# A change to a kernel

A Trainium2 kernel in raw Bass. Each change is traced through the code before it is run; then its result is given, and at the end why.

## The inputs

From the reference program:

~~~python
D_MODEL = 2048
BATCH = 1
SEQ = 256
DEPTH = 1
CHUNK = 64
Q_BLOCK = 128
ROPE_THETA = 10000.0
EPS = 1e-6
DA_HEADS = 8
DA_HEAD_DIM = 128
DA_V_DIM = 2 * DA_HEAD_DIM
DA_QK_WIDTH = DA_HEADS * 2 * DA_HEAD_DIM
DA_WIDTH = DA_HEADS * DA_V_DIM
RW_HEAD_DIM = 64
RW_HEADS = D_MODEL // RW_HEAD_DIM
RW_WIDTH = RW_HEADS * RW_HEAD_DIM
RW_DECAY_RANK = max(32, int(round(math.sqrt(D_MODEL) * 1.8 / 32)) * 32)
RW_AAA_RANK = max(32, int(round(math.sqrt(D_MODEL) * 1.8 / 32)) * 32)
RW_GATE_RANK = max(32, int(round(0.6 * D_MODEL ** 0.8 / 32)) * 32)
RW_GN_EPS = 1e-5 * RW_HEAD_DIM
RW_TOTAL = 3 * RW_WIDTH + RW_DECAY_RANK + RW_AAA_RANK + RW_GATE_RANK
D_FF = -(-8 * D_MODEL // (3 * 256)) * 256
OFF_DA_Q = 0
OFF_DA_K = OFF_DA_Q + DA_QK_WIDTH
OFF_DA_V = OFF_DA_K + DA_QK_WIDTH
OFF_RW = OFF_DA_V + DA_WIDTH
OFF_GATE = OFF_RW + RW_TOTAL
N_IN = OFF_GATE + 2 * D_MODEL
HEAD_DIM = 64
S5_CH = D_MODEL // 4
S5_GROUP = 16
S5_NG = S5_CH // S5_GROUP
S5_P = 64
NSA_KV = 4
def setup_inputs(seed=0):
    out = dict(first_inputs(seed))
    for name, value in second_inputs(seed + 1).items():
        if name != "x":
            out[name + "_2"] = value
    return out
def setup_inputs(seed=0):
    import zlib
    import numpy as np
    out = dict(_drawn_inputs(seed))
    spreads = {}
    factors = {'b_gate': 8.0,
     'rw_w_up': 4.356,
     'rw_k_k': 8.106,
     'rw_ln_b': 8.0,
     's5_lambda_re_2': 64.0,
     's5_lambda_im_2': 64.0,
     's5_log_dt_2': 64.0,
     's5_b_re_2': 64.0,
     's5_b_im_2': 64.0,
     's5_c_re_2': 64.0,
     's5_c_im_2': 64.0,
     's5_b_glu_2': 64.0,
     'nsa_cmp_pos_2': 35.389,
     'rel_bias_2': 6.234,
     'ffn_conv_b_2': 34.545,
     'ln_g_2': 8.275,
     'ln_b_2': 8.452}
    for name, (base, spread) in spreads.items():
        noise = np.random.default_rng([zlib.crc32(name.encode()), seed]).standard_normal(out[name].shape)
        drawn = base * np.exp(spread * noise) if base else spread * noise
        out[name] = __import__('jax').numpy.asarray(drawn.astype(out[name].dtype))
    for name, factor in factors.items():
        out[name] = (out[name] * factor).astype(out[name].dtype)
    return out
~~~

## The kernel

This version passes the check below. Parts that the changes do not touch are left out, as marked.

~~~python
import math
from contextlib import ExitStack
import numpy as np
import concourse.bass as bass
from concourse import mybir
F32 = mybir.dt.float32
ALU = mybir.AluOpType
ACT = mybir.ActivationFunctionType
AX = mybir.AxisListType
P = 128
D = 2048
T = 256
# ... lines 13 to 19 left out
RW_HEADS = 32
RW_TILES = RW_HEADS // 2
C = 64
NCH = T // C
# ... lines 24 to 54 left out
        slot += int(units * slots)
        bank += units
        store += units if name in STORED else 0
    return out, slot, store
# ... lines 59 to 70 stand in the diff
CONST_AT, _at = {}, 0
for _n, _w in CONSTS:
    CONST_AT[_n] = (_at, _at + _w)
    _at += _w
CONST_W = _at
# ... lines 76 to 79 left out
MISC_AT, _at = {}, 0
for _n, _w in MISC:
    MISC_AT[_n] = (_at, _at + _w)
    _at += _w
MISC_W = _at
def constants():
# ... lines 86 to 100 left out
    half = 64
    inv = np.float32(10000.0) ** (-np.arange(half, dtype=np.float32) / np.float32(half))
# ... lines 103 to 105 left out
    put("chunk_keep", (np.arange(T) % C != 0)[None, :].astype(np.float32))
# ... lines 107 to 112 left out
    kk, qq = i[:, None], np.arange(T)[None, :]
    put("past_mask", np.concatenate([kk < qq, (kk < qq)[:, 0:P]], 1))
# ... lines 115 to 118 left out
NSA_AT, _at = {}, 0
for _n, _w in NSA_CONSTS:
    NSA_AT[_n] = (_at, _at + _w)
    _at += _w
NSA_CONST_W = _at
# ... lines 124 to 142 left out
def build(nc, t_in, t_out):
    ctx = ExitStack()
    with ctx:
# ... lines 146 to 150 left out
        def sem(name):
            if name not in sems:
                sems[name] = ctx.enter_context(nc.semaphore(name))
            return sems[name]
# ... lines 155 to 159 left out
        arena = sb("arena", [P, ARENA])
        consts = sb("consts", [P, CONST_W])
        params = sb("params", [P, 16 * len(NORMS) + MISC_W])
        small = sb("small", [P, 64])
        psg = [ctx.enter_context(nc.psum_tensor(f"product_bank{i}", [P, 512], F32)) for i in range(4)]
        pm = [ctx.enter_context(nc.psum_tensor(f"mixer_bank{i}", [P, 512], F32)) for i in range(4)]
# ... lines 166 to 174 left out
        def carve(*widths, at=0):
            out = []
            for w in widths:
                out.append(arena[:, at:at + w])
                at += w
            assert at <= ARENA, at
            return out
        units = scratch("units", [N_STORED, P, 512])
        keep = scratch("rwkv_keep", [RW_TILES, P, KEEP_W])
        l_units = scratch("l_units", [P, C * C])
        m_units = scratch("m_units", [P, C * C])
        bias_rows = scratch("bias_rows", [16, 384])
        kc_dram = scratch("kc_dram", [4, C, 16])
# ... lines 188 to 230 left out
        def wait(eng, s, value):
            if not isinstance(value, int) or value > 0:
                eng.wait_ge(s, value)
        def products(pe, name, src, ready=None, count=1):
# ... lines 235 to 239 left out
            def unit(i, j):
# ... lines 241 to 243 left out
                for n in range(slots):
# ... lines 245 to 251 left out
                    for half in range(2):
                        for k in range(st.blocks):
                            kk = n * st.blocks + k
# ... lines 255 to 265 left out
        def quarters(pe, name, src, ready=None, count=1):
# ... lines 267 to 285 left out
        def unit_done(eng, st, i, j):
            slots, per_slot = int(max(1, st.slots)), max(1, int(1 / st.slots))
            eng.wait_ge(w_used, i * 4 * slots + st.slot + (j // per_slot + 1) * slots)
        def store_units(act, name):
            st = PLAN[name]
            def unit(i, j):
# ... lines 292 to 294 left out
                act.activation(ostage[:, o, :], psg[b][:, :], ACT.Copy).then_inc(bank_free[b], 1)
                act.wait_ge(bank_free[b], i + (st.bank + j) // 4 + 1)
                row = i * 4 + (st.store + j)
                act.dma_start(units[bass.ds(row, 1), :, :].rearrange("o p n -> p (o n)") if not isinstance(row, int)
                              else units[row, :, :], ostage[:, o, :]).then_inc(stored[o], 16)
            groups(act, st)(unit)
        def store_quarters(act, name):
            st = PLAN[name]
            for u in range(st.units):
# ... lines 304 to 309 left out
                act.activation(ostage[:, o, :], psg[b][:, :], ACT.Copy).then_inc(bank_free[b], 1)
# ... lines 311 to 313 left out
        def stage_stored(eng, name):
            st = PLAN[name]
            end = st.store + st.units
            for o in range(RING):
                wait(eng, stored[o], 16 * ((end - o + RING - 1) // RING))
        def load_inputs(pool):
# ... lines 320 to 322 left out
            pool.memset(small[:, 0:1], EPS)
            pool.memset(small[:, 1:2], DA_EPS)
            pool.memset(small[:, 2:3], GN_EPS)
            pool.memset(small[:, 3:4], LN_EPS)
            pool.memset(small[:, 4:5], math.pi / 2).then_inc(sem("small_set"), 1)
        eps_col = {EPS: 0, DA_EPS: 1, GN_EPS: 2}
        def norm_space():
            sq, r = carve(DB * T, T, at=11264)
            return sq.rearrange("p (b t) -> p b t", b=DB), r
        def bc_b(v):
            return v.unsqueeze(1).to_broadcast([P, DB, T])
        def bc_t(v):
            return v.unsqueeze(2).to_broadcast([P, DB, T])
        TURN = {n: k + 1 for k, n in enumerate(["mix_pre", "mix_post", "ffn_pre", "ffn_post", "norm1", "norm2", "norm3"])}
        def rms_act(act, tag, src, ready=None):
# ... lines 338 to 340 left out
            act.activation(sq, src, ACT.Square).then_inc(sem("norm_squares"), 1)
            act.wait_ge(sem("norm_sum"), TURN[tag])
            act.activation(r, pm[0][:, 0:T], ACT.Sqrt, bias=small[:, 0:1]).then_inc(sem("norm_root"), 1)
# ... lines 344 to 349 left out
        def rms_dve(dve, tag, src, gain, dst, add_to=None, done=None):
# ... lines 351 to 354 left out
            dve.tensor_tensor(dst, src, bc_b(r), ALU.mult)
            dve.drain()
            last = dve.tensor_tensor(dst, dst, bc_t(norm_param(gain)), ALU.mult)
            if add_to is not None:
                dve.drain()
                last = dve.tensor_tensor(add_to, add_to, dst, ALU.add)
            last.then_inc(sem(done), 1)
        def ln_act(act, n):
# ... lines 363 to 366 left out
            act.activation(r, pm[1][:, 0:T], ACT.Sqrt, bias=small[:, 3:4]).then_inc(sem("norm_root"), 1)
# ... lines 368 to 395 left out
        def into_y(act, name):
            st = PLAN[name]
            def unit(i, j):
                b = (st.bank + j) % 4
                unit_done(act, st, i, j)
                act.activation(yT[:, 2 * j:2 * j + 2, :], psg[b][:, :].rearrange("p (h t) -> p h t", h=2),
                               ACT.Copy).then_inc(bank_free[b], 1)
            for u in range(st.units):
# ... lines 404 to 419 stand in the diff
        def rw1_pool(pool):
            pool.memset(rwx[:, :, :, 0:1], 0.0).then_inc(sem("rw_prev_zero"), 1)
            stage_stored(pool, "lora")
            lo = PLAN["lora"].store
            pool.dma_start(arena[:, 4096:4096 + 512], units[lo, :, :]).then_inc(sem("lora_loaded"), 16)
            pool.dma_start(rw["gl"], units[lo + 1, :, :]).then_inc(sem("lora_loaded"), 16)
            for b in range(RW_TILES):
                s = b % 2
                if b >= 2:
                    pool.wait_ge(sem("rw1_tile_done"), b - 1)
                got = sem(f"rw1_in{s}")
                pool.dma_start(rwp[:, s, :], t_in["rw_pack"][b, :, :]).then_inc(got, 16)
                for c in range(3):
                    j = 16 * c + b
                    pool.dma_start(rwx[:, s, c, 1:257], rwkv_unit(j // 2)[:, (j % 2) * T:(j % 2) * T + T])\
                        .then_inc(got, 16)
# ... lines 436 to 442 stand in the diff
            dve.wait_ge(sem("params_loaded"), 16)
            for n, (buf, mu) in enumerate([(rw["wl"], "mu_wl"), (rw["al"], "mu_al"),
                                           (rw["gl"][:, 0:256], "mu_gl0"), (rw["gl"][:, 256:512], "mu_gl1")]):
# ... lines 446 to 448 left out
                dve.tensor_scalar(rw["d"][:, 0:1], buf[:, 0:1], -1.0, None, ALU.mult)
                dve.drain()
                last = dve.scalar_tensor_tensor(buf, rw["d"], misc(mu), buf, ALU.mult, ALU.add)
# ... lines 452 to 472 stand in the diff
                dve.tensor_scalar(rw["kp"], rw["a"], -1.0, pcol(s, "k_a"), ALU.add, ALU.mult)
                dve.drain()
                dve.tensor_tensor_scan(rw["cum"], const("chunk_keep"), rw["sg"], 0.0, ALU.mult, ALU.add)
                dve.scalar_tensor_tensor(rw["kp"], rw["kp"], 1.0, xk, ALU.add, ALU.mult)
                dve.drain()
                dve.tensor_tensor(rw["cumex"], rw["cum"], rw["sg"], ALU.subtract)
                dve.scalar_tensor_tensor(rw["rk"], xr, pcol(s, "r_k"), rw["kp"], ALU.mult, ALU.mult)\
                    .then_inc(sem("rw1_cum"), 1)
                dve.wait_ge(sem("rw1_norm"), b1)
                dve.tensor_scalar(rw["nrm"], rw["nrm"], 1e-12, None, ALU.max)
                dve.drain()
                dve.reciprocal(rw["nrm"], rw["nrm"])
                dve.drain()
                dve.tensor_tensor(rw["kk"], rw["kk"], rw["nrm"], ALU.mult)
# ... lines 487 to 514 stand in the diff
            act.activation(rw["gl"], rw["gl"], ACT.Sigmoid).then_inc(sem("lora_ready"), 1)
            def keep_tile(i, s):
                b1 = 2 * i + s + 1
# ... lines 518 to 547 stand in the diff
                act.wait_ge(sem("rw1_kk_sum"), b1)
                act.activation(rw["nrm"], pm[0][:, 0:256], ACT.Sqrt).then_inc(sem("rw1_norm"), 1)
                act.wait_ge(sem("rw1_cum"), b1)
                act.activation(rw["Pex"], rw["cumex"], ACT.Exp)
                act.activation(rw["Pin"], rw["cum"], ACT.Exp)
# ... lines 553 to 562 stand in the diff
                yield from tile(b // 2, b % 2)
        def rw1_pe(pe):
            pe.wait_ge(sem("lora_ready"), 1)
            def tile(i, s):
                b1 = 2 * i + s + 1
                pe.wait_ge(sem(f"rw1_in{s}"), 64 * i + 64)
                if not (isinstance(i, int) and i == 0 and s == 0):
                    pe.wait_ge(sem("rw1_rows"), b1 - 1)
                    pe.wait_ge(sem("rw1_tile_done"), b1 - 1)
                    pe.wait_ge(sem("rw1_bonus"), b1 - 1)
                pe.matmul(pm[3][:, 0:256], rwp[0:LORA, s, 0:P], rw["wl"][0:LORA, :], start=True, stop=True)
                pe.matmul(pm[3][:, 256:512], rwp[0:LORA, s, P:2 * P], rw["al"][0:LORA, :], start=True, stop=True)\
                    .then_inc(sem("rw1_lora_w"), 1)
                pe.matmul(pm[1][:, 0:256], rwp[:, s, 2 * P:3 * P], rw["gl"][:, 0:256], start=True, stop=False)
                pe.matmul(pm[1][:, 0:256], rwp[:, s, 3 * P:4 * P], rw["gl"][:, 256:512], start=False, stop=True)\
                    .then_inc(sem("rw1_lora_g"), 1)
                yield
                pe.wait_ge(sem("rw1_kk_sq"), b1)
                pe.matmul(pm[0][:, 0:256], const("head_ones"), rw["sq"], start=True, stop=True)\
                    .then_inc(sem("rw1_kk_sum"), 1)
                pe.wait_ge(sem("rw1_norm"), b1)
                pe.wait_ge(sem("rw1_cum"), b1)
                pe.matmul(pm[0][:, 256:512], const("head_ones"), rw["rk"], start=True, stop=True)\
# ... lines 586 to 592 stand in the diff
                            pe.wait_ge(sem("rw1_bonus"), b1)
                        out = pm[3][:, n * P:n * P + P] if n < 4 else pm[0][:, (n - 4) * P:(n - 4) * P + P]
                        mm = pe.transpose(out, src[:, half * P:half * P + P], const("identity"))
                mm.then_inc(sem("rw1_turned"), 1)
                for kind, src in enumerate([rw["Bt"], rw["Kt"]]):
                    for c in range(NCH):
                        for head in range(2):
# ... lines 600 to 606 stand in the diff
            for b in range(RW_TILES):
                yield from tile(b // 2, b % 2)
# ... lines 609 to 618 stand in the diff
            dve.drain()
            dve.memset(inv_M[:, 0:C * C:C + 1], 1.0)
            dve.wait_ge(sem("inv_in"), 16)
            dve.drain()
            for t in range(1, C):
                tmp = inv_tmp[:, 0:t * t].rearrange("p (c s) -> p c s", c=t)
                dve.tensor_tensor(tmp, M[:, 0:t, 0:t],
                                  L[:, 0:t, t:t + 1].rearrange("p s o -> p o s").to_broadcast([P, t, t]), ALU.mult)
                dve.drain()
                last = dve.reduce_sum(M[:, 0:t, t:t + 1], tmp, AX.X)
# ... lines 629 to 631 left out
        def inv_act(act):
            act.wait_ge(sem("inv_done"), 1)
            act.dma_start(m_units, inv_M).then_inc(sem("inv_stored"), 16)
        GT = 4
        r2_keep, r2_M, r2_X, r2_U, r2_S, r2_Y, r2_d, r2_sq = carve(
            GT * KEEP_W, GT * 256, 512, 512, 256, GT * 256, 512, 512, at=4096)
# ... lines 638 to 671 stand in the diff
                        for rows in (0, 1):
                            if rows:
                                pe.drain()
                            for r, quadrant, out, lhs, rhs in terms:
                                if r == rows:
                                    last = pe.matmul(out, lhs, rhs, start=quadrant not in seen, stop=True,
                                                     skip_group_check=True)
                                    seen.add(quadrant)
                        return last
                    terms = []
# ... lines 682 to 689 stand in the diff
                    for g, head in heads:
                        h, u = 2 * g + head, 2 * head + c // 2
                        mm = pe.matmul(pm[1][tb, h * 64:h * 64 + 64], r2m[tb, g, u, :],
                                       r2_X[tb, h * 64:h * 64 + 64], start=True, stop=True)
# ... lines 694 to 696 left out
                    for g, head in heads:
                        h, j = 2 * g + head, slice(64 * head, 64 * head + 64)
                        out = pm[3][j, g * 64:g * 64 + 64]
                        pe.matmul(out, row(0, g, head), r2_U[tb, h * 64:h * 64 + 64], start=True, stop=False)
                        mm = pe.matmul(out, row(1, g, head), row(2, g, head), start=False, stop=True)
                    mm.then_inc(sem("rw2_S_sum"), 1)
                    if k:
                        pe.wait_ge(sem("rw2_Y"), k)
                    terms = []
                    for g, head in heads:
# ... lines 707 to 715 stand in the diff
                    q = (GT // 2) * n + pair
                    pe.wait_ge(sem("rw2_Y"), NCH * (n + 1))
                    pe.matmul(pm[0][:, :], const("head_mean"), r2_Y[:, pair * 512:pair * 512 + 512], start=True, stop=True)\
# ... lines 719 to 723 left out
            for n in range(RW_TILES // GT):
                yield from group(n)
        def rw2_act(act):
            def group(n):
                for c in range(NCH):
                    k = NCH * n + c
                    tb = slice(64 * (c % 2), 64 * (c % 2) + 64)
                    act.wait_ge(sem("rw2_X_sum"), k + 1)
                    act.activation(r2_X[tb, :], pm[0][tb, :], ACT.Copy).then_inc(sem("rw2_X"), 1)
                    yield
                    act.wait_ge(sem("rw2_U_sum"), k + 1)
                    act.activation(r2_U[tb, :], pm[1][tb, :], ACT.Copy).then_inc(sem("rw2_U"), 1)
                    yield
                    act.wait_ge(sem("rw2_Y_sum"), k + 1)
                    if n and c == 0:
                        act.wait_ge(sem("rw2_group_done"), n)
                    act.activation(r2_Y.rearrange("p (g t) -> p g t", g=GT)[:, :, c * C:c * C + C],
                                   pm[2][:, 0:256].rearrange("p (g t) -> p g t", g=GT), ACT.Copy)\
                        .then_inc(sem("rw2_Y"), 1)
                    yield
                for pair in range(GT // 2):
                    q = (GT // 2) * n + pair
# ... lines 746 to 749 left out
                    act.activation(r2_sq, pm[1][:, :], ACT.Sqrt, bias=small[:, 2:3]).then_inc(sem("rw2_root"), 1)
                    yield
            for n in range(RW_TILES // GT):
# ... lines 753 to 759 stand in the diff
                for c in range(NCH):
                    k = NCH * n + c
                    dve.wait_ge(sem("rw2_S_sum"), k + 1)
                    if c == NCH - 1:
                        continue
                    S3 = r2_S.rearrange("p (g i) -> p g i", g=GT)
# ... lines 766 to 774 stand in the diff
                    dve.wait_ge(sem("rw2_mean"), q + 1)
                    if q:
                        dve.drain()
# ... lines 778 to 783 left out
                    for h in range(2):
                        g = 2 * pair + h
                        b = GT * n + g
                        d = r2_d[:, h * 256:h * 256 + 256]
# ... lines 788 to 796 stand in the diff
                yield from group(n)
        SB_AT, NSA_AT_HEAD, XA_AT = DA_HEADS, DA_HEADS + 8, DA_HEADS + 8 + 16
        NSA_SOFT_AT, XA_SOFT_AT = DA_HEADS, DA_HEADS + 16
        oaT = arena[:, 0:4096].rearrange("p (b t) -> p b t", b=DB)
        DA_AT = 12288
        (da_in, da_q, da_k, da_t, da_s, da_p, da_pt, da_sq, da_r, da_st) = carve(
            2 * 1536, 512, 512, 512, 768, 384, 384, 512, 256, 16, at=DA_AT)
        dain = da_in.rearrange("p (s c n) -> p s c n", s=2, c=3)
        LAM = small[:, 20:22]
        def da_pool(pool):
            stage_stored(pool, "v")
            for h in range(DA_HEADS):
                s = h % 2
# ... lines 810 to 816 stand in the diff
            pe.wait_ge(sem("lam_in"), 1)
            pe.wait_ge(sem("rw1_rows"), RW_TILES)
            pe.wait_ge(sem("rw1_tile_done"), RW_TILES)
            pe.matmul(pm[0][:, 0:2], const("ones"), da_st[:, 0:2], start=True, stop=True).then_inc(sem("lam_sum"), 1)
            pe.wait_ge(sem("lam_done"), 1)
            def head(i, s):
# ... lines 823 to 851 left out
                    .then_inc(sem("da_sq_sum"), 1)
                yield
                pe.wait_ge(sem("attn_head_done"), h1)
# ... lines 855 to 861 stand in the diff
            dve.drain()
            dve.tensor_scalar(LAM[:, 1:2], LAM[:, 0:1], -LAMBDA_INIT, None, ALU.add)
            dve.tensor_scalar(da_st[:, 14:16], misc("subln"), 1.0 - LAMBDA_INIT, None, ALU.mult)
            dve.drain().then_inc(sem("lam_done"), 1)
            def head(i, s):
# ... lines 867 to 869 left out
                two = lambda v: v.rearrange("p (m t) -> p m t", m=2)
                rep = lambda n: const(n).unsqueeze(1).to_broadcast([P, 2, T])
                dve.tensor_tensor(two(da_q), two(dain[:, s, 0, :]), rep("cos"), ALU.mult)
                dve.tensor_tensor(two(da_k), two(dain[:, s, 1, :]), rep("cos"), ALU.mult)
                dve.wait_ge(sem("da_rotated"), h1)
                dve.tensor_tensor(two(da_t), two(pm[0][:, :]), rep("sin"), ALU.mult)
                dve.tensor_tensor(two(da_sq), two(pm[1][:, :]), rep("sin"), ALU.mult)
# ... lines 877 to 881 left out
                S = da_s.rearrange("p (m n) -> p m n", m=2)
# ... lines 883 to 896 left out
                for qb, (a, z) in enumerate([(0, 256), (256, 384)]):
                    dve.tensor_scalar(da_t[:, a:z], S[:, 0, a:z], da_st[:, 8 + 2 * qb:9 + 2 * qb], None, ALU.mult)
                dve.drain()
                for qb, (a, z) in enumerate([(0, 256), (256, 384)]):
                    last = dve.scalar_tensor_tensor(da_p[:, a:z], S[:, 1, a:z], da_st[:, 12 + qb:13 + qb], da_t[:, a:z],
                                                    ALU.mult, ALU.add)
                last.then_inc(sem("attn_probs"), 1)
# ... lines 904 to 909 left out
                for e in range(2):
                    o = oaT[:, 2 * h + e, :] if isinstance(h, int) else \
                        arena[:, bass.ds(h * 512 + e * 256, 256)]
                    last = dve.scalar_tensor_tensor(o, pm[3][:, e * T:e * T + T], da_st[:, 14 + e:15 + e], da_r,
                                                    ALU.mult, ALU.mult)
                last.then_inc(sem("attn_head_done"), 1)
                yield
            for h in range(DA_HEADS):
                yield from head(h // 2, h % 2)
        def da_act(act):
            act.wait_ge(sem("lam_sum"), 1)
            act.activation(da_st[:, 2:4], pm[0][:, 0:2], ACT.Exp).then_inc(sem("lam_exp"), 1)
            def head(i, s):
# ... lines 923 to 925 left out
                S = da_s.rearrange("p (m n) -> p m n", m=2)
                for qb, (a, z) in enumerate([(0, 256), (256, 384)]):
# ... lines 928 to 934 left out
                act.activation(da_pt, pm[2][:, 0:384], ACT.Copy).then_inc(sem("attn_pt"), 1)
# ... lines 936 to 940 left out
                act.activation(da_r, pm[2][:, 0:256], ACT.Sqrt, scale=1.0 / 256, bias=small[:, 1:2])\
                    .then_inc(sem("da_root"), 1)
                yield
            for h in range(DA_HEADS):
                yield from head(h // 2, h % 2)
        gates = arena[:, 4096:4096 + 8192].rearrange("p (b t) -> p b t", b=32)
        mixT = hT[:, :, :]
        def gates_pool(pool):
            stage_stored(pool, "gates")
            pool.wait_ge(sem("rw2_group_done"), RW_TILES // GT)
# ... lines 951 to 954 left out
        def branch_a_act(act):
            st = PLAN["branch_a"]
            act.wait_ge(w_used, PLAN["gates"].slot + 16)
            for u in range(8):
# ... lines 959 to 963 left out
                act.activation(mixT[:, 2 * u:2 * u + 2, :], psg[b][:, :].rearrange("p (h t) -> p h t", h=2), ACT.Copy)\
# ... lines 965 to 967 left out
        def gates_dve(dve):
            b = params[:, 16 * NORMS.index("b_gate_a"):16 * NORMS.index("b_gate_a") + 32]
            for w in range(2):
                g = gates[:, 16 * w:16 * w + 16, :]
                dve.wait_ge(sem(f"gates_in{w}"), 128)
                dve.tensor_tensor(g, g, b[:, 16 * w:16 * w + 16].unsqueeze(2).to_broadcast([P, 16, T]), ALU.add)\
# ... lines 974 to 1009 left out
        def ffn_dve(dve):
            st = PLAN["ffn_in"]
            def unit(i, j):
# ... lines 1013 to 1015 left out
                dst = fT[:, u, :] if isinstance(u, int) else arena[:, bass.ds(u * T, T)]
# ... lines 1017 to 1073 left out
        def s5_dve(dve):
# ... lines 1075 to 1149 left out
            X = [s5_x[:, 256 * n:256 * n + 256] for n in range(8)]
# ... lines 1151 to 1155 left out
            for i in range(ST):
# ... lines 1157 to 1182 left out
                S = s5_t[:, 3072 + 512 * (i % 2):3072 + 512 * (i % 2) + 512]
# ... lines 1184 to 1197 left out
            for n in range(4):
                dve.wait_ge(sem("s5_glu"), n + 1)
                last = tt(hT[:, n, :], s5zT[:, n, :], s5yT[:, n, :], ALU.mult)
            last.then_inc(sem("s5_done"), 1)
            yield
        def s5_pe(pe):
# ... lines 1204 to 1212 left out
            def outputs(i):
# ... lines 1214 to 1217 left out
                S = s5_t[:, 3072 + 512 * (i % 2):3072 + 512 * (i % 2) + 512]
# ... lines 1219 to 1288 left out
        def sb_act(act):
            def output(h):
                r, b = slice(64 * (h % 2), 64 * (h % 2) + 64), h // 2
                act.wait_ge(sem("attn_out"), SB_AT + h + 1)
                act.activation(hT[r, 4 + b, :], pm[3][r, 0:256], ACT.Copy).then_inc(sem("attn_head_done"), 1)
# ... lines 1294 to 1333 left out
        at = 2048 + 2048 + 1024 + 2056 + 768 + 480 + 96 + NSA_CONST_W
# ... lines 1335 to 1350 left out
        def nsa_pool(pool):
# ... lines 1352 to 1358 left out
            for j in range(2):
                u = units[PLAN["nkc"].store + j, :, :]
                for par in range(2):
                    src = u[64 * par:64 * par + 64, :].rearrange("p (g t) -> p g t", g=2)
# ... lines 1363 to 1365 left out
                for par in range(2):
                    src = u[64 * par:64 * par + 64, :].rearrange("p (g t) -> p g t", g=2)
# ... lines 1368 to 1374 left out
            for h in range(NH):
                if h >= 2:
                    pool.wait_ge(sem("attn_scores"), NSA_AT_HEAD + h - 1)
                row = bias_rows[h, :]
# ... lines 1379 to 1460 left out
        def nsa_act(act):
# ... lines 1462 to 1488 left out
            for h in range(NH):
# ... lines 1490 to 1500 left out
                act.activation(hT[r, 8 + b, :], bank[0][r, 0:256], ACT.Copy).then_inc(sem("attn_head_done"), 1)
        def nsa_dve(dve):
# ... lines 1503 to 1513 left out
            for h in range(NH):
# ... lines 1515 to 1548 left out
                for qb in range(2):
                    v = n_cs[:, 16 * qb:16 * qb + 15]
                    last = dve.tensor_scalar(v, v, n_st[:, 28 + qb:29 + qb], None, ALU.mult)
                last.then_inc(sem("attn_probs"), 1)
# ... lines 1553 to 1555 left out
        def xa_pool(pool):
            stage_stored(pool, "xq")
            pool.wait_ge(sem("ln_done"), 1)
            for n in range(2):
                for dst, name in ((x_q, "xq"), (x_k, "mem_k"), (x_v, "mem_v")):
                    pool.dma_start(dst[:, 512 * n:512 * n + 512], units[PLAN[name].store + n, :, :]).then_inc(sem("xa_in"), 16)
# ... lines 1562 to 1581 left out
        def xa_act(act):
            sc = float(P) ** -0.5
            for h in range(XH):
# ... lines 1585 to 1590 left out
                act.activation(x_pt, pm[1][:, :], ACT.Copy).then_inc(sem("attn_pt"), 1)
                act.wait_ge(sem("attn_out"), XA_AT + h + 1)
                act.activation(xoT[:, h, :], pm[2][:, 0:T], ACT.Copy).then_inc(sem("attn_head_done"), 1)
        def xa_dve(dve):
            for h in range(XH):
# ... lines 1596 to 1602 left out
                for qb in range(2):
                    v = x_s[:, qb * T:qb * T + T]
                    last = dve.tensor_scalar(v, v, x_st[:, 4 + qb:5 + qb], None, ALU.mult)
                last.then_inc(sem("attn_probs"), 1)
# ... lines 1607 to 1632 left out
        def conv_dve(dve):
# ... lines 1634 to 1637 left out
            def unit(i, j):
# ... lines 1639 to 1643 left out
                U, V = cvu[:, j % 4, :, :], cvt[:, j % 2, :, :]
# ... lines 1645 to 1650 left out
                for h in range(2):
                    last = dve.scalar_tensor_tensor(V[:, h, :], U[:, h, 0:256], col(h, 0), V[:, h, :], ALU.mult, ALU.add)
# ... lines 1653 to 1655 left out
                dst = fT[:, u, :] if isinstance(u, int) else arena[:, bass.ds(u * T, T)]
# ... lines 1657 to 1788 left out
def slots_of(w, blocks, cols=256):
    rows, n = w.shape
# ... lines 1791 to 1847 left out
def lay_out(i):
# ... lines 1849 to 1863 left out
    mu = i["rw_mu"][0]
# ... lines 1865 to 1885 left out
    tiles = lambda w: w.reshape(w.shape[0], RW_TILES, P).transpose(1, 0, 2)
# ... lines 1887 to 1914 left out
~~~

## The check

Each version is built for the chip and then run in the instruction-level simulator with its race detector on. The run must end, and the outputs must be finite and agree with the reference within bounds. A version can fail by a data race, a semaphore race, a deadlock, NaN or inf, wrong values, a read of memory that it has not written, or a refusal by the build. The simulator fills memory that was never written with NaN and refuses most reads of bytes that still belong to an earlier tile. The race detector takes semaphore waits and drains, with what follows from them, as order. Queue order serves between TensorE's matmuls and transposes, except in the row-tile case below; on another engine it does not order a compute instruction's write after an earlier compute instruction's read, whatever the distance. It also counts as data races, when nothing orders them, two engines on one PSUM bank and 32-partition quadrant, reads included; two matmuls from different row tiles of one tiling mode into one bank and quadrant; and two Pool instructions in which different Q7 cores both read or both write the same 16 partitions, the cores being counted from each operand's start partition. A wait on an engine's compute instruction covers its earlier compute instructions. Most reads of SBUF or PSUM bytes last written under another tensor's name are refused, padding included.

## Change 1, to the kernel above

~~~diff
--- before.py
+++ after.py
@@ -59,12 +59,11 @@
 PLAN, N_SLOTS, N_STORED = plan()
 RW_PACK = ["mu_r", "mu_k", "mu_v", "w0", "a0", "k_k", "k_a", "r_k", "ln_w", "ln_b"]
 RW_PW = 4 * P + len(RW_PACK)
-KEEP = {"AR": 512, "rows": 768, "GK": 512, "GBR": 256, "bonus": 256, "g": 256, "PC": 4}
-KEEP_AT, _at = {}, 0
-for _n, _w in KEEP.items():
-    KEEP_AT[_n] = (_at, _at + _w)
-    _at += _w
-KEEP_W = _at
+HALF_AT = {"AR": 0, "rows": 256, "GK": 640, "GBR": 896}
+HALF_W = 1024
+KEEP_AT = {"bonus": (2 * HALF_W, 2 * HALF_W + T), "g": (2 * HALF_W + T, 2 * HALF_W + 2 * T),
+           "PC": (2 * HALF_W + 2 * T, 2 * HALF_W + 2 * T + NCH)}
+KEEP_W = KEEP_AT["PC"][1]
 CONSTS = [("identity", P), ("ones", P), ("ones_mean", P), ("head_ones", P), ("head_mean", P), ("rotate", P),
           ("cos", T), ("sin", T), ("chunk_keep", T), ("gram_mask", P), ("chunk_mask", 384),
           ("later", P), ("past_mask", 384)]
@@ -404,16 +403,22 @@
                 unit(0, u)
             act.drain().then_inc(sem("y_ready"), 1)
         rw = {}
-        (rw["wl"], rw["al"], rw["gl"], rw["pack"], rw["p"], rw["x"], rw["sg"], rw["a"], rw["g"], rw["kk"],
+        (rw["wl"], rw["al"], rw["gl"], rw["pack"], rw["p"], rw["x"], rw["sg"], rw["a"], rw["kk"],
          rw["sq"], rw["nrm"], rw["cum"], rw["cumex"], rw["Pex"], rw["Pin"], rw["Pinv"], rw["kka"], rw["Bt"],
-         rw["kp"], rw["Kt"], rw["AR"], rw["rk"], rw["bonus"], rw["rows"], rw["GB"], rw["GK"], rw["d"]) = carve(
-            256, 256, 512, 2 * RW_PW, 2 * 3 * 257, 768, 256, 256, 256, 256,
+         rw["kp"], rw["Kt"], rw["rk"], rw["d"], rw["keep1"], rw["L1"]) = carve(
+            256, 256, 512, 2 * RW_PW, 2 * 3 * 257, 768, 256, 256, 256,
             256, 256, 256, 256, 256, 256, 256, 256, 256,
-            256, 256, 512, 256, 256, 768, 512, 512, 256, at=4096)
+            256, 256, 256, 256, KEEP_W, 256, at=4096)
+        rw["keep0"], rw["L0"], rw["x1"] = carve(KEEP_W, 256, 768)
+        rw_keep = [rw["keep0"], rw["keep1"]]
+        rw_L = [rw["L0"], rw["L1"]]
+        rw_halves = [k[:, 0:2 * HALF_W].rearrange("p (h n) -> p h n", h=2) for k in rw_keep]
         rwp = rw["pack"].rearrange("p (s n) -> p s n", s=2)
         rwx = rw["p"].rearrange("p (s c n) -> p s c n", s=2, c=3)
-        PC_out = small[:, 8:12]
-        KEPT = 16 * 9
+        KEPT = 16 * 3
+        def all_kept(eng):
+            for s in range(2):
+                eng.wait_ge(sem(f"rw1_keeps{s}"), KEPT * RW_TILES // 2)
         def rwkv_unit(u):
             st = PLAN["rkv"]
             return units[st.store + u, :, :]
@@ -436,7 +441,7 @@
         def pcol(s, name):
             c = 4 * P + RW_PACK.index(name)
             return rwp[:, s, c:c + 1]
-        xr, xk, xv = (rw["x"][:, 256 * c:256 * c + 256] for c in range(3))
+        rw_x = [[x[:, 256 * c:256 * c + 256] for c in range(3)] for x in (rw["x"], rw["x1"])]
         def rw1_dve(dve):
             dve.wait_ge(sem("lora_loaded"), 32)
             dve.wait_ge(sem("consts_loaded"), 16)
@@ -452,21 +457,22 @@
             last.then_inc(sem("lora_mixed"), 1)
             dve.wait_ge(sem("rw_prev_zero"), 1)
             dve.wait_ge(sem("lora_ready"), 1)
-            def tile(i, s):
-                b1 = 2 * i + s + 1
-                dve.wait_ge(sem(f"rw1_in{s}"), 64 * i + 64)
-                if not (isinstance(i, int) and i == 0 and s == 0):
-                    dve.wait_ge(sem("rw1_keeps"), KEPT * (b1 - 1))
-                dx = rw["GB"]
-                for c, (x, mu) in enumerate([(xr, "mu_r"), (xk, "mu_k"), (xv, "mu_v")]):
-                    t = [rw["d"], rw["kka"], rw["kp"]][c]
+            def shift(b):
+                s = b % 2
+                dve.wait_ge(sem(f"rw1_in{s}"), 64 * (b // 2) + 64)
+                steps = list(zip(rw_x[s], ["mu_r", "mu_k", "mu_v"], [rw["d"], rw["kka"], rw["kp"]]))
+                for c, (x, mu, t) in enumerate(steps):
                     dve.tensor_tensor(t, rwx[:, s, c, 0:256], rwx[:, s, c, 1:257], ALU.subtract)
                 dve.drain()
-                for c, (x, mu) in enumerate([(xr, "mu_r"), (xk, "mu_k"), (xv, "mu_v")]):
-                    t = [rw["d"], rw["kka"], rw["kp"]][c]
-                    last = dve.scalar_tensor_tensor(x, t, pcol(s, mu), rwx[:, s, c, 1:257], ALU.mult, ALU.add)
-                dve.drain()
-                dve.tensor_scalar(rw["kk"], xk, pcol(s, "k_k"), None, ALU.mult).then_inc(sem("rw1_kk_raw"), 1)
+                for c, (x, mu, t) in enumerate(steps):
+                    dve.scalar_tensor_tensor(x, t, pcol(s, mu), rwx[:, s, c, 1:257], ALU.mult, ALU.add)
+                dve.drain()
+                dve.tensor_scalar(rw["kk"], rw_x[s][1], pcol(s, "k_k"), None, ALU.mult).then_inc(sem("rw1_kk_raw"), 1)
+            def tile(b, s):
+                b1 = b + 1
+                xr, xk, xv = rw_x[s]
+                if b >= 2:
+                    dve.wait_ge(sem(f"rw1_keeps{s}"), KEPT * (b // 2))
                 yield
                 dve.wait_ge(sem("rw1_sigmoids"), b1)
                 dve.tensor_scalar(rw["sg"], rw["sg"], -math.exp(-0.5), None, ALU.mult)
@@ -487,28 +493,39 @@
                 dve.drain()
                 dve.tensor_tensor(rw["kka"], rw["kk"], rw["a"], ALU.mult)
                 dve.wait_ge(sem("rw1_powers"), b1)
-                ar = rw["AR"].rearrange("p (c w t) -> p c w t", c=NCH, w=2)
-                v3 = lambda v: v.rearrange("p (c t) -> p c t", c=NCH)
-                dve.scalar_tensor_tensor(ar[:, :, 0, :], v3(rw["kk"]), -1.0, v3(rw["Pex"]), ALU.mult, ALU.mult)
-                dve.drain()
-                dve.tensor_tensor(ar[:, :, 1, :], v3(xr), v3(rw["Pin"]), ALU.mult)
+                halves = rw_halves[s]
+                for half in range(2):
+                    ar = halves[:, half, 0:256].rearrange("p (c w t) -> p c w t", c=2, w=2)
+                    of_half = lambda v: v[:, half * P:half * P + P].rearrange("p (c t) -> p c t", c=2)
+                    dve.scalar_tensor_tensor(ar[:, :, 0, :], of_half(rw["kk"]), -1.0, of_half(rw["Pex"]),
+                                             ALU.mult, ALU.mult)
+                    dve.tensor_tensor(ar[:, :, 1, :], of_half(xr), of_half(rw["Pin"]), ALU.mult)
                 dve.tensor_tensor(rw["Bt"], rw["kka"], rw["Pinv"], ALU.mult)
                 dve.tensor_tensor(rw["Kt"], rw["kp"], rw["Pinv"], ALU.mult)
-                dve.tensor_copy(PC_out, rw["Pin"][:, C - 1:T:C]).then_inc(sem("rw1_operands"), 1)
-                yield
+                a, z = KEEP_AT["PC"]
+                dve.tensor_copy(rw_keep[s][:, a:z], rw["Pin"][:, C - 1:T:C])
+                dve.drain().then_inc(sem("rw1_operands"), 1)
+                yield
+                if b + 1 < RW_TILES:
+                    shift(b + 1)
                 dve.wait_ge(sem("rw1_bonus_sum"), b1)
-                dve.tensor_tensor(rw["bonus"], pm[0][:, 256:512], xv, ALU.mult).then_inc(sem("rw1_bonus"), 1)
+                a, z = KEEP_AT["bonus"]
+                dve.tensor_tensor(rw_keep[s][:, a:z], pm[0][:, 256:512], xv, ALU.mult).then_inc(sem("rw1_bonus"), 1)
                 dve.wait_ge(sem("rw1_grams"), b1)
                 m = const("gram_mask").unsqueeze(1).to_broadcast([P, 2, 128])
+                L = rw_L[s].rearrange("p (head h t) -> p head h t", head=2, h=2)
                 for head in range(2):
-                    for kind, dst in enumerate([rw["GB"], rw["GK"]]):
-                        two = lambda v: v.rearrange("p (u n) -> p u n", u=2)
-                        last = dve.tensor_tensor(two(dst[:, 256 * head:256 * head + 256]),
-                                                 two(pm[1 + head][:, 256 * kind:256 * kind + 256]), m, ALU.mult)
-                last.then_inc(sem("rw1_tile_done"), 1)
-                yield
+                    gb, gk = (pm[1 + head][:, 256 * kind:256 * kind + 256].rearrange("p (h n) -> p h n", h=2)
+                              for kind in range(2))
+                    at_k, at_b = HALF_AT["GK"] + 128 * head, HALF_AT["GBR"] + 64 * head
+                    dve.tensor_tensor(L[:, head, :, :], gb[:, :, 0:C], m[:, :, 0:C], ALU.mult)
+                    dve.tensor_tensor(halves[:, :, at_b:at_b + C], gb[:, :, C:2 * C], m[:, :, C:2 * C], ALU.mult)
+                    dve.tensor_tensor(halves[:, :, at_k:at_k + 128], gk, m, ALU.mult)
+                dve.drain().then_inc(sem("rw1_tile_done"), 1)
+                yield
+            shift(0)
             for b in range(RW_TILES):
-                yield from tile(b // 2, b % 2)
+                yield from tile(b, b % 2)
         def rw1_act(act):
             act.wait_ge(sem("lora_mixed"), 1)
             act.activation(rw["wl"], rw["wl"], ACT.Tanh)
@@ -518,30 +535,22 @@
                 act.wait_ge(sem("rw1_tile_done"), b1)
                 act.wait_ge(sem("rw1_rows"), b1)
                 row = 2 * i + s
-                dst = keep[row, :, :] if isinstance(i, int) else keep[bass.ds(row, 1), :, :].rearrange("o p n -> p (o n)")
-                for name, src in [("AR", rw["AR"]), ("rows", rw["rows"]), ("GK", rw["GK"]),
-                                  ("bonus", rw["bonus"]), ("g", rw["g"]), ("PC", PC_out)]:
-                    a, z = KEEP_AT[name]
-                    act.dma_start(dst[:, a:z], src).then_inc(sem("rw1_keeps"), 16)
-                a, z = KEEP_AT["GBR"]
-                gb = rw["GB"].rearrange("p (u w t) -> p u w t", u=4, w=2)
-                act.dma_start(dst[:, a:z].rearrange("p (u t) -> p u t", u=4), gb[:, :, 1, :]).then_inc(sem("rw1_keeps"), 16)
+                stored_ = sem(f"rw1_keeps{s}")
+                act.dma_start(keep[row, :, :], rw_keep[s]).then_inc(stored_, 16)
+                lu = l_units.rearrange("(b u par) (s t) -> b par s u t", u=4, par=2, s=C)
                 for par in range(2):
-                    base = 8 * row if isinstance(i, int) else 8 * row
-                    src = gb[64 * par:64 * par + 64, :, 0, :]
-                    lu = l_units.rearrange("(b u par) (s t) -> b par s u t", u=4, par=2, s=C)
-                    d = lu[row, par, :, :, :] if isinstance(i, int) else \
-                        lu[bass.ds(row, 1), par, :, :, :].rearrange("o s u t -> s (o u) t")
-                    act.dma_start(d, src).then_inc(sem("rw1_keeps"), 16)
+                    src = rw_L[s][64 * par:64 * par + 64, :].rearrange("p (u t) -> p u t", u=4)
+                    act.dma_start(lu[row, par, :, :, :], src).then_inc(stored_, 16)
             def tile(i, s):
                 b1 = 2 * i + s + 1
-                if b1 > 1:
-                    act.wait_ge(sem("rw1_keeps"), KEPT * (b1 - 1))
+                if i:
+                    act.wait_ge(sem(f"rw1_keeps{s}"), KEPT * i)
                 act.wait_ge(sem("rw1_lora_w"), b1)
                 act.activation(rw["sg"], pm[3][:, 0:256], ACT.Sigmoid, bias=pcol(s, "w0"))
                 act.activation(rw["a"], pm[3][:, 256:512], ACT.Sigmoid, bias=pcol(s, "a0"))
                 act.wait_ge(sem("rw1_lora_g"), b1)
-                act.activation(rw["g"], pm[1][:, 0:256], ACT.Copy).then_inc(sem("rw1_sigmoids"), 1)
+                a, z = KEEP_AT["g"]
+                act.activation(rw_keep[s][:, a:z], pm[1][:, 0:256], ACT.Copy).then_inc(sem("rw1_sigmoids"), 1)
                 act.wait_ge(sem("rw1_kk_raw"), b1)
                 act.activation(rw["sq"], rw["kk"], ACT.Square).then_inc(sem("rw1_kk_sq"), 1)
                 yield
@@ -553,10 +562,12 @@
                 act.activation(rw["Pinv"], rw["cum"], ACT.Exp, scale=-1.0).then_inc(sem("rw1_powers"), 1)
                 yield
                 act.wait_ge(sem("rw1_turned"), b1)
-                r = rw["rows"].rearrange("p (q n) -> p q n", q=6)
-                act.activation(r[:, 0:4, :], pm[3][:, 0:512].rearrange("p (q n) -> p q n", q=4), ACT.Copy)
-                act.activation(r[:, 4:6, :], pm[0][:, 0:256].rearrange("p (q n) -> p q n", q=2), ACT.Copy)\
-                    .then_inc(sem("rw1_rows"), 1)
+                at = HALF_AT["rows"]
+                r = rw_halves[s][:, :, at:at + 3 * P].rearrange("p h (q n) -> p q h n", q=3)
+                for q in range(2):
+                    act.activation(r[:, q, :, :], pm[3][:, 256 * q:256 * q + 256].rearrange("p (h n) -> p h n", h=2), ACT.Copy)
+                act.activation(r[:, 2, :, :], pm[0][:, 0:256].rearrange("p (h n) -> p h n", h=2), ACT.Copy)
+                act.drain().then_inc(sem("rw1_rows"), 1)
                 keep_tile(i, s)
                 yield
             for b in range(RW_TILES):
@@ -586,7 +597,7 @@
                     .then_inc(sem("rw1_bonus_sum"), 1)
                 yield
                 pe.wait_ge(sem("rw1_operands"), b1)
-                for q, src in enumerate([rw["Bt"], rw["Kt"], xv]):
+                for q, src in enumerate([rw["Bt"], rw["Kt"], rw_x[s][2]]):
                     for half in range(2):
                         n = 2 * q + half
                         if n == 4:
@@ -600,7 +611,8 @@
                             j = slice(64 * head, 64 * head + 64)
                             u = 2 * kind + c // 2
                             mm = pe.matmul(pm[1 + head][64 * (c % 2):64 * (c % 2) + 64, u * 128:u * 128 + 128],
-                                           src[j, c * C:c * C + C], rw["AR"][j, c * 128:c * 128 + 128],
+                                           src[j, c * C:c * C + C],
+                                           rw_halves[s][j, c // 2, c % 2 * 128:c % 2 * 128 + 128],
                                            start=True, stop=True)
                 mm.then_inc(sem("rw1_grams"), 1)
                 yield
@@ -609,10 +621,10 @@
         inv_L, inv_M = carve(C * C, C * C, at=4096)
         inv_tmp = yT[:, :, :].rearrange("p b t -> p (b t)")
         def inv_pool(pool):
-            pool.wait_ge(sem("rw1_keeps"), KEPT * RW_TILES)
+            all_kept(pool)
             pool.dma_start(inv_L, l_units).then_inc(sem("inv_in"), 16)
         def inv_dve(dve):
-            dve.wait_ge(sem("rw1_keeps"), KEPT * RW_TILES)
+            all_kept(dve)
             L = inv_L.rearrange("p (s t) -> p s t", s=C)
             M = inv_M.rearrange("p (c t) -> p c t", c=C)
             dve.memset(inv_M, 0.0)
@@ -638,34 +650,49 @@
         r2k = r2_keep.rearrange("p (g n) -> p g n", g=GT)
         r2m = r2_M.rearrange("p (g u t) -> p g u t", g=GT, u=4)
         obT = yT
-        def kept(name, g):
+        r2_halves = r2k[:, :, 0:2 * HALF_W].rearrange("p g (h n) -> p g h n", h=2)
+        r2_PC = small[:, 24:24 + 2 * GT * NCH].rearrange("p (s g c) -> p s g c", s=2, g=GT)
+        def kept(name, g, c, at, width):
+            a = HALF_AT[name] + at
+            return r2_halves[:, g, c // 2, a:a + width]
+        def kept_all(name, g):
             a, z = KEEP_AT[name]
             return r2k[:, g, a:z]
         def rw2_pool(pool):
             pool.wait_ge(sem("inv_stored"), 16)
             pool.wait_ge(sem("attn_head_done"), DA_HEADS)
+            mu = m_units.rearrange("(b h u par) (s t) -> b par u s h t", u=2, par=2, h=2, s=C)
             for n in range(RW_TILES // GT):
+                tiles = keep[GT * n:GT * n + GT, :, :].rearrange("g p n -> p g n")
+                for half in range(2):
+                    if n:
+                        pool.wait_ge(sem("rw2_Y_sum"), NCH * (n - 1) + 2 * half + 2)
+                    got = sem(f"rw2_in{half}")
+                    pool.dma_start(r2_halves[:, :, half, :], tiles[:, :, half * HALF_W:half * HALF_W + HALF_W])\
+                        .then_inc(got, 16)
+                    if half == 0:
+                        a, z = KEEP_AT["PC"]
+                        pool.dma_start(r2_PC[:, n % 2, :, :], tiles[:, :, a:z]).then_inc(got, 16)
+                    for g in range(GT):
+                        for par in range(2):
+                            pool.dma_start(r2m[64 * par:64 * par + 64, g, half:4:2, :], mu[GT * n + g, par, half, :, :, :])\
+                                .then_inc(got, 16)
                 if n:
                     pool.wait_ge(sem("rw2_group_done"), n)
-                for g in range(GT):
-                    b = GT * n + g
-                    pool.dma_start(r2k[:, g, :], keep[b, :, :]).then_inc(sem("rw2_in"), 16)
-                    for par in range(2):
-                        mu = m_units.rearrange("(b u par) (s t) -> b par s u t", u=4, par=2, s=C)
-                        pool.dma_start(r2m[64 * par:64 * par + 64, g, :, :], mu[b, par, :, :, :])\
-                            .then_inc(sem("rw2_in"), 16)
-        def rw2_steps(n):
-            return 16 * 3 * GT * (n + 1)
+                pool.dma_start(r2k[:, :, 2 * HALF_W:2 * HALF_W + 2 * T], tiles[:, :, 2 * HALF_W:2 * HALF_W + 2 * T])\
+                    .then_inc(sem("rw2_in_all"), 16)
+        def rw2_loads(half, n):
+            return 16 * (2 * GT + 2 - half) * (n + 1)
         def rw2_pe(pe):
             def group(n):
-                pe.wait_ge(sem("rw2_in"), rw2_steps(n))
                 for c in range(NCH):
+                    if c % 2 == 0:
+                        pe.wait_ge(sem(f"rw2_in{c // 2}"), rw2_loads(c // 2, n))
                     k = NCH * n + c
                     tb = slice(64 * (c % 2), 64 * (c % 2) + 64)
                     pe.wait_ge(sem("rw2_S"), k + 1)
                     par = c % 2
-                    row = lambda q, g, head: kept("rows", g)[tb, q * 256 + (c // 2) * P + 64 * head:
-                                                            q * 256 + (c // 2) * P + 64 * head + 64]
+                    row = lambda q, g, head: kept("rows", g, c, q * P + 64 * head, 64)[tb, :]
                     heads = [(g, head) for g in range(GT) for head in range(2)]
                     def by_rows(terms):
                         seen = set()
@@ -682,8 +709,8 @@
                     for g, head in heads:
                         h, j, u = 2 * g + head, slice(64 * head, 64 * head + 64), 2 * head + c // 2
                         out = pm[0][tb, h * 64:h * 64 + 64]
-                        terms.append((head, par, out, kept("AR", g)[j, c * 128:c * 128 + 64], r2_S[j, g * 64:g * 64 + 64]))
-                        terms.append((par, par, out, kept("GK", g)[tb, u * 128:u * 128 + 64], row(2, g, head)))
+                        terms.append((head, par, out, kept("AR", g, c, par * 128, 64)[j, :], r2_S[j, g * 64:g * 64 + 64]))
+                        terms.append((par, par, out, kept("GK", g, c, head * 128, 64)[tb, :], row(2, g, head)))
                     by_rows(terms).then_inc(sem("rw2_X_sum"), 1)
                     yield
                     pe.wait_ge(sem("rw2_X"), k + 1)
@@ -707,9 +734,9 @@
                         h, j, u = 2 * g + head, slice(64 * head, 64 * head + 64), 2 * head + c // 2
                         out = pm[2][j, g * 64:g * 64 + 64]
                         terms.append((head, head, out, r2_S[j, g * 64:g * 64 + 64],
-                                      kept("AR", g)[j, c * 128 + 64:c * 128 + 128]))
-                        terms.append((par, head, out, r2_U[tb, h * 64:h * 64 + 64], kept("GBR", g)[tb, u * 64:u * 64 + 64]))
-                        terms.append((par, head, out, row(2, g, head), kept("GK", g)[tb, u * 128 + 64:u * 128 + 128]))
+                                      kept("AR", g, c, par * 128 + 64, 64)[j, :]))
+                        terms.append((par, head, out, r2_U[tb, h * 64:h * 64 + 64], kept("GBR", g, c, head * 64, 64)[tb, :]))
+                        terms.append((par, head, out, row(2, g, head), kept("GK", g, c, head * 128 + 64, 64)[tb, :]))
                     by_rows(terms).then_inc(sem("rw2_Y_sum"), 1)
                     yield
                 for pair in range(GT // 2):
@@ -753,7 +780,7 @@
                 yield from group(n)
         def rw2_dve(dve):
             def group(n):
-                dve.wait_ge(sem("rw2_in"), rw2_steps(n))
+                dve.wait_ge(sem("rw2_in0"), rw2_loads(0, n))
                 if n:
                     dve.wait_ge(sem("rw2_Y_sum"), NCH * n)
                 dve.memset(r2_S, 0.0).then_inc(sem("rw2_S"), 1)
@@ -766,9 +793,9 @@
                     dve.wait_ge(sem("rw2_Y_sum"), k + 1)
                     dve.tensor_tensor(S3, S3, pm[3][:, 0:256].rearrange("p (g i) -> p g i", g=GT), ALU.add)
                     dve.drain()
-                    a, z = KEEP_AT["PC"]
-                    dve.tensor_tensor(S3, S3, r2k[:, :, a + c:a + c + 1].to_broadcast([P, GT, 64]), ALU.mult)\
+                    dve.tensor_tensor(S3, S3, r2_PC[:, n % 2, :, c:c + 1].to_broadcast([P, GT, 64]), ALU.mult)\
                         .then_inc(sem("rw2_S"), 1)
+                dve.wait_ge(sem("rw2_in_all"), 16 * (n + 1))
                 for pair in range(GT // 2):
                     q = (GT // 2) * n + pair
                     y = r2_Y[:, pair * 512:pair * 512 + 512]
@@ -788,9 +815,9 @@
                         dve.tensor_scalar(d, d, norm_param("ln_w")[:, b:b + 1], norm_param("ln_b")[:, b:b + 1],
                                           ALU.mult, ALU.add)
                         dve.drain()
-                        dve.tensor_tensor(d, d, kept("bonus", g), ALU.add)
+                        dve.tensor_tensor(d, d, kept_all("bonus", g), ALU.add)
                         dve.drain()
-                        last = dve.tensor_tensor(obT[:, b, :], d, kept("g", g), ALU.mult)
+                        last = dve.tensor_tensor(obT[:, b, :], d, kept_all("g", g), ALU.mult)
                 last.then_inc(sem("rw2_group_done"), 1)
                 yield
             for n in range(RW_TILES // GT):
@@ -810,7 +837,7 @@
                 if h >= 2:
                     pool.wait_ge(sem("attn_head_done"), h - 1)
                 elif h == 0:
-                    pool.wait_ge(sem("rw1_keeps"), KEPT * RW_TILES)
+                    all_kept(pool)
                 for c, row in enumerate([PLAN["qk"].store + h, PLAN["qk"].store + 8 + h, PLAN["v"].store + h]):
                     pool.dma_start(dain[:, s, c, :], units[row, :, :]).then_inc(sem(f"da_in{s}"), 16)
         def da_pe(pe):
@@ -855,7 +882,7 @@
             for h in range(DA_HEADS):
                 yield from head(h // 2, h % 2)
         def da_dve(dve):
-            dve.wait_ge(sem("rw1_keeps"), KEPT * RW_TILES)
+            all_kept(dve)
             dve.tensor_tensor(da_st[:, 0:2], misc("lam_q"), misc("lam_k"), ALU.mult).then_inc(sem("lam_in"), 1)
             dve.wait_ge(sem("lam_exp"), 1)
             dve.tensor_tensor(LAM[:, 0:1], da_st[:, 3:4], da_st[:, 2:3], ALU.subtract)
~~~

### Trace

1. Hunks in order.
 - Layout: `KEEP` becomes `HALF_AT` (two halves of 1024) plus bonus, g, PC.
 - Carve: drops g, AR, rows, GB, GK, bonus; adds `keep1`, `L1` high and `keep0`, `L0`, `x1` at arena 0. `KEPT` is now 16*3; `rw1_keeps` splits by parity.
 - `rw_x`: x is doubled. `shift(b)` is hoisted into tile b-1.
 - DVE: AR is written by halves; PC, bonus, GK, GBR and L go to the slot.
 - ACT: g and rows go to the slot; `keep_tile` has 3 DMAs.
 - PE: operands come from the slots. `inv_*` and `da_*` use `all_kept`.
 - rw2: loads are per half on `rw2_in0`, `rw2_in1`, `rw2_in_all`; PC lands in `small[:, 24:56]`.

2. Space. `KEEP_W` = 2048+512+4 = 2564, as before. The upper carve is 1024+1044+1542+768+768+2304+1024+2564+256 = 11294 columns from 4096, ending at 15390 (before: 15386). The DA carve already reaches 19216, so it fits. The low carve is 2564+256+768 = 3588, below 4096. Any earlier user of arena 0:4096 would stand in left-out lines; the printed later user `oaT` is written by `da_dve`, which starts with `all_kept(dve)`.

3. Slot contents. AR 0:256, rows 256:640, GK 640:896 and GBR 896:1024 fill each half. Bonus, g and PC fill the rest, so `act.dma_start(keep[row, :, :], rw_keep[s])` reads no unwritten column.

4. Index check, c = 3, head = 1. The gram goes to pm[2], rows 64:128, u = 2*kind+1, so h = 1. `halves[:, :, at_k:at_k + 128]` with at_k = 768 puts it in half 1; rw2 reads `kept("GK", g, c, head * 128, 64)`, column 640+128 of half 1. These agree. GBR is at 896+64 on both sides. L uses (head, h), hence u = 2*head+h, the order of `l_units`. For rows, pm[3] block n = 2q+half becomes `r[:, q, h, :]`, read at q*P + 64*head. These agree too.

5. Slot reuse. `keep_tile` gives 3*16 = 48 per tile. At b = 2, DVE waits `rw1_keeps0` >= 48 and ACT (i = 1) waits 48, tile 0's whole store. At b = 15 the wait is 48*7 on slot 1. `all_kept` waits 48*8 per slot. A slot's next DMAs follow a wait for the previous ones, so increments do not mix.

6. Does losing ACT's wait on all earlier stores expose `sg` or `a`? PE waits `rw1_tile_done` b1-1 before the LoRA products, and ACT waits `rw1_lora_w` b1. Tile b-1's DVE reads precede the drained `rw1_tile_done`, so the order holds.

7. Hoisted `shift(b+1)`. It overwrites d, kka, kp, kk and the other x. Bt and Kt read kka and kp before `dve.drain().then_inc(sem("rw1_operands"), 1)`, which orders those reads. ACT's Square of kk precedes `rw1_kk_sum`, hence the `rw1_norm` that DVE waited for. The other x was last read by tile b-1's transposes and bonus, behind `rw1_grams` and the drained `rw1_tile_done`. For `rw1_in`, pool loads tile b+1 (b = 1) after `rw1_tile_done` >= 1, already met, so no cycle forms.

8. PSUM in rw1. PE still waits `rw1_bonus` before the n = 4 transpose into pm[0], and `rw1_rows` and `rw1_tile_done` before rewriting pm[3], pm[1] and pm[0]. `act.drain().then_inc(sem("rw1_rows"), 1)` covers all three row copies. No new bank overlap appears.

9. Removed DVE drain. The old order was: write kka, wait `rw1_powers`, first AR product, `dve.drain()`, second AR product, `dve.tensor_tensor(rw["Bt"], rw["kka"], rw["Pinv"], ALU.mult)`. The new order has `dve.tensor_tensor(rw["kka"], rw["kk"], rw["a"], ALU.mult)`, the wait, four AR products, then Bt, with no drain until after the PC copy. Is kka's write ordered before Bt's read?

10. The candidate edge is `dve.wait_ge(sem("rw1_powers"), b1)`. That increment is on ACT's `Pinv` Exp, which waited for `rw1_cum`; DVE raised `rw1_cum` on the rk product, before kka was issued. ACT's earlier wait is `rw1_kk_sum`, older still. So `rw1_powers` says nothing of kka. The drain in front of kka covers kk only. No semaphore is incremented on kka.

11. Does queue order serve? The Trainium skill's VectorE page says the flush between DVE operations does not make a same-engine read-after-write safe, and lists a semaphore, an intervening DVE operation or forced strict ordering as removing the staleness it measured. Four products intervene here, so silicon would probably read fresh bytes. The check, however, counts waits and drains as order, and grants queue order to TensorE only. The pair is therefore unordered, in tile 0 and in every later tile: a RAW race on `rw["kka"]`, 256 columns in 128 partitions.

12. Neighbours of the removed drain. The AR products read kk (drained) and Pex, Pin (ACT, by semaphore); `Kt` reads kp, drained after its last write. Only kka loses its order.

13. rw2 loads. Half 0 counts 8+1+1 = 10 DMAs and half 1 counts 9; `rw2_loads` gives 160 and 144 per group. At n = 1, half 0 waits `rw2_Y_sum` >= 2 and half 1 waits 4. Y is each chunk's last reader of the slot, after X, U and S. Bonus and g wait for `rw2_group_done`. DVE waits `rw2_in_all` >= 16(n+1), which pool reaches without needing that group. At n = 3 the same waits give 10, 12 and 3; there is no cycle.

14. PC double buffer. Group n's load into slot n % 2 follows Y of group n-1, which needs `rw2_S` of group n-1, after group n-2's PC reads. Columns 24:56 of `small` fit in 64; other users of those columns are not printed.

15. Forecast. Layouts, counts and slot reuse close. One place does not: Bt reads kka with neither drain nor wait after its write, on every schedule and from the first tile. The likely first failure is a data race on `rw["kka"]`. The doubt is whether the detector lets four intervening VectorE operations order a read after a write.

Verdict before the run: it fails with a data race (chance of passing: 30 in 100).

### Result

The version failed with a data race.

~~~text
RaceCondition: Single-core race (core 0)
READ(arena) without proper synchronization with prior op WRITE(arena) which is DVE instruction #32, but this READ is only synchronized with DVE instructions through #31.
Prior Instruction I-9549 : DVE TensorTensor out=[dt.float32@arena_set+11034:[[19328, 128], [1, 256]]] in=[dt.float32@arena_set+8986:[[19328, 128], [1, 256]], dt.float32@arena_set+8730:[[19328, 128], [1, 256]]] op=AluOpType.mult 
Current Instruction I-9555 : DVE TensorTensor out=[dt.float32@arena_set+11290:[[19328, 128], [1, 256]]] in=[dt.float32@arena_set+11034:[[19328, 128], [1, 256]], dt.float32@arena_set+10778:[[19328, 128], [1, 256]]] op=AluOpType.mult 
~~~

## Trying a fix

Steps 9 to 11 found this fault. In the message, 11034 is `rw["kka"]`, written by I-9549 (DVE #32); I-9555 reads it into `Bt` at 11290, synchronized only through #31. A drain after that write supplies the missing order; step 12's neighbours need none.

~~~diff
--- before.py
+++ after.py
@@ -493,4 +493,5 @@
                 dve.drain()
                 dve.tensor_tensor(rw["kka"], rw["kk"], rw["a"], ALU.mult)
+                dve.drain()
                 dve.wait_ge(sem("rw1_powers"), b1)
                 halves = rw_halves[s]
~~~

The drain orders the write of `kka` before the read for `Bt` in every tile, and no count or column changes. It waits on no other engine, so it adds no cycle. The remaining risk is a fault hidden behind the first: users of arena 0:4096 and of `small[:, 24:56]` in left-out lines, or rw2, where a group's products may now start before the previous `rw2_group_done`; there `rw2_S` still follows the previous group's DVE work. Chance of passing: 80 in 100.

The patched version passed the check.

The run confirms that one drain after the `kka` write is enough for the check; the patched version was not run on a chip. It cures the fault, since the write completes before `Bt` reads it. It gives back one drain at an earlier place, and so also orders the AR products after the `kka` product, though none reads `kka`. No other place had to change for the check to pass. One remark before the run is wrong: a group's products cannot start before the previous `rw2_group_done`. PE's first product waits for the `rw2_S` of that group's `dve.memset(r2_S, 0.0)`, which DVE issues after the instruction that raises `rw2_group_done`; only the loads of the halves, of `PC` and of `r2m` may now start before it. The hunks passed together; none is proven alone.

## Why change 1 failed

The check's own text decides: waits and drains, with what follows from them, are order, and queue order serves TensorE only. Before the change, the drain between the two AR products stood between the write of `kka` and its read for `Bt`. For the chip, the Trainium skill's VectorE page reports one intervening operation removing the staleness where measured; four intervene here, so a chip would likely read `kka` correctly (not run), with no general guarantee.

The trace in hindsight. Steps 9 to 11 decided it and hold. Step 15's doubt is settled: the detector gave the four intervening products no ordering force. Its words "neither drain nor wait after its write" are false as they stand: the wait on `rw1_powers` comes after the write, but its increment does not follow from that write. Step 2 on earlier users of arena 0:4096 and step 14 on other columns of `small` rested on left-out lines.

To carry over. When a drain is dropped on an engine other than TensorE, list, for the order within that engine, every write since the last remaining drain that a later instruction of that engine reads or overwrites, and every read whose bytes a later one writes. Then follow each remaining semaphore wait back to whether its increment is ordered after that write or read. Intervening operations did not count as order in this check.
